# A change to a kernel

A Trainium2 kernel in raw Bass. Each change is traced through the code before it is run; then its result is given, and at the end why.

## The inputs

From the reference program:

~~~python
D_MODEL = 1024
BATCH = 1
SEQ = 256
DEPTH = 1
GRID_W = 64
CTX_LEN = 256
N_BRANCH = 3
BRANCH_WIDTH = D_MODEL // 2
POOL_WINDOWS = (2, 4, 8, 16)
POOL_GROUPS = len(POOL_WINDOWS)
POOL_GROUP_DIM = BRANCH_WIDTH // POOL_GROUPS
DIFF_HEAD_DIM = 64
DIFF_HEADS = BRANCH_WIDTH // (2 * DIFF_HEAD_DIM)
DIFF_V_DIM = 2 * DIFF_HEAD_DIM
DIFF_QK_WIDTH = DIFF_HEADS * 2 * DIFF_HEAD_DIM
DIFF_V_WIDTH = DIFF_HEADS * DIFF_V_DIM
ROPE_AXIS_FREQS = DIFF_HEAD_DIM // 4
ROPE_THETA = 10000.0
Q_BLOCK = 128
RWKV_HEAD = 64
RWKV_HEADS = BRANCH_WIDTH // RWKV_HEAD
RWKV_WIDTH = RWKV_HEADS * RWKV_HEAD
DECAY_LORA = 64
AAA_LORA = 64
GATE_LORA = 128
RWKV_SPLITS = (RWKV_WIDTH, RWKV_WIDTH, RWKV_WIDTH, 2 * DECAY_LORA, 2 * AAA_LORA, GATE_LORA)
RWKV_IN = 3 * RWKV_WIDTH + 2 * DECAY_LORA + 2 * AAA_LORA + GATE_LORA
IN_SPLITS = (BRANCH_WIDTH, DIFF_QK_WIDTH, DIFF_QK_WIDTH, DIFF_V_WIDTH, RWKV_IN, N_BRANCH * D_MODEL)
N_GROUPS = 4
EXPERTS_PER_GROUP = 8
TOP_K = 2
N_MOD = 6
def setup_inputs(seed=0):
    out = dict(first_inputs(seed))
    for name, value in second_inputs(seed + 1).items():
        if name != "x":
            out[name + "_2"] = value
    return out
def setup_inputs(seed=0):
    import zlib
    import numpy as np
    out = dict(_drawn_inputs(seed))
    spreads = {}
    factors = {'norm1_g': 2.801,
     'pool_scale': 2.903,
     'q_norm_g': 6.383,
     'k_norm_g': 5.819,
     'lambda_qk': 8.0,
     'subln_g': 4.424,
     'decay_w2': 4.473,
     'aaa_a2': 3.102,
     'k_k': 3.183,
     'gn_w': 6.814,
     'gn_b': 7.977,
     'mla_q_norm_2': 8.0,
     'mla_kv_norm_2': 8.0,
     'na_rel_bias_2': 28.394,
     'swa_sinks_2': 56.404}
    for name, (base, spread) in spreads.items():
        noise = np.random.default_rng([zlib.crc32(name.encode()), seed]).standard_normal(out[name].shape)
        drawn = base * np.exp(spread * noise) if base else spread * noise
        out[name] = jnp.asarray(drawn.astype(out[name].dtype))
    for name, factor in factors.items():
        out[name] = (out[name] * factor).astype(out[name].dtype)
    return out
~~~

## The kernel

This version passes the check below. Parts that the changes do not touch are left out, as marked.

~~~python
import math
from contextlib import ExitStack
import numpy as np
import concourse.bass as bass
from concourse import mybir
F32 = mybir.dt.float32
U32 = mybir.dt.uint32
I32 = mybir.dt.int32
ALU = mybir.AluOpType
ACT = mybir.ActivationFunctionType
AX = mybir.AxisListType.X
P = 128
D = 1024
KD = D // P
SEQ = 256
CTX = 256
# ... lines 17 to 36 left out
UPT = TILE // P
# ... lines 38 to 72 left out
        before = a < b if d == 0 else a > b
        upto = a <= b if d == 0 else a >= b
        after = a > b if d == 0 else a < b
# ... lines 76 to 101 left out
PARAM_WIDTHS = [
    ("c1", 16), ("c2", 16), ("b_ada", 96), ("mod_b0", 96), ("mod_b1", 96), ("norm1_g", 8), ("norm2_g", 8),
# ... lines 104 to 111 left out
N_ADA = 48 * KD
# ... lines 113 to 121 left out
ADA = N_ADA // UPT
N_TILES = PRE + POST
for _n in (N_ADA, N_QKVP, N_RW, N_MERGE, N_OUT, N_EVEN, N_FFN, N_ODD):
    assert _n % UPT == 0
# ... lines 126 to 130 left out
        self.full, self.back, self.chain = full, back, chain
# ... lines 132 to 151 left out
    def does(self, ins):
        ins.then_inc(self.chain, 1)
        self.n_chain += 1
        self.eng.wait_ge(self.chain, self.at("chain_" + self.name, self.n_chain))
    def signals(self, ins, name):
        sem = self.named(name)
        ins.then_inc(sem, 1)
        self.own[name] = self.own.get(name, 0) + 1
        self.eng.wait_ge(sem, self.at(name, self.own[name]))
def build(nc, dram, out):
    with ExitStack() as ctx:
# ... lines 163 to 165 left out
        def S(name):
            if name not in sems:
                sems[name] = ctx.enter_context(nc.semaphore(name))
            return sems[name]
# ... lines 170 to 176 left out
        mod2a = sb("mod2a", 96)
        mod2b = sb("mod2b", 96)
# ... lines 179 to 192 left out
        banks = [ctx.enter_context(nc.psum_tensor(f"bank{i}", [P, 512], F32)) for i in range(8)]
        H = Ht[:, :].rearrange("p (k t) -> p k t", k=KD)
        A = At[:, :].rearrange("p (k t) -> p k t", k=KD)
# ... lines 196 to 198 left out
        def Q(name, i=0, n=1):
            o, w = PARAM_AT[name]
            return par[:, o + i:o + i + n]
# ... lines 202 to 211 left out
        back = {n: S(f"{n}_gave_back") for n in ("act", "dve")}
# ... lines 213 to 227 left out
        cond2 = A[:, 4, 0:CTX].rearrange("p (k n) -> p k n", k=KD)
# ... lines 229 to 253 left out
        for d, spans in enumerate((((15360, 2048), (19456, 1280)), ((20736, 2048), (22784, 2560)))):
            o, o2 = spans[0][0], spans[1][0]
            SC[d] = dict(
# ... lines 257 to 312 left out
        qk_sq = region(ATT + 3072, 1024, "p (x t) -> p x t", x=2)
        rs2 = region(ATT, 1024, "p (x t) -> p x t", x=2)
        pads = [region(ATT + 1024 + 288 * x, 288) for x in range(4)]
        dstd = region(ATT + 5120, 1024, "p (h t) -> p h t", h=4)
        RKs = region(19456, 1024, "p (j t) -> p j t", j=4)
        bon = region(10240, 256)
        rtmp = region(ATT2, 256)
        cnt_c, swa_c = region(16640, 1024), region(5120, 512)
        def ktvt(d):
# ... lines 322 to 327 stand in the diff
                        nm=small[:, MX + 8 * (u % 4):MX + 8 * (u % 4) + 2],
                        den=small[:, MX + 8 * (u % 4) + 2:MX + 8 * (u % 4) + 4],
                        inv=small[:, MX + 8 * (u % 4) + 4:MX + 8 * (u % 4) + 6],
                        aux=small[:, MX + 8 * (u % 4) + 6:MX + 8 * (u % 4) + 8])
        def pair(u, base, qk, nk, pv, to, bias=None, sink=None, comb=False, need=()):
            return dict(work(u, base), qk=qk, nk=nk, pv=pv, out=to, bias=bias, sink=sink, comb=comb, need=need)
        HALF = (slice(0, 64), slice(64, 128))
        def diff_pairs():
            out = []
            for h in range(4):
                for qt in range(2):
                    qs = slice(qt * P, (qt + 1) * P)
                    out.append(pair(len(out), ATT, [(q_in[r, h, qs], k_in[r, h, :]) for r in HALF], T,
                                    [lambda x, h=h: v_in[:, x, h * P:(h + 1) * P]], w1a[:, h, qs], comb=True))
            return out
# ... lines 343 to 383 left out
        def _(pe):
            st = {"n": 0, "rr": 0, "unit": 0, "loop": None, "banks": 8, "full": full, "back": back, "ring": ring_full, "free": tile_free}
            gave = {"act": 0, "dve": 0}
# ... lines 387 to 400 left out
            def done(j, last):
# ... lines 402 to 404 left out
                gave[reader] += 1
                last_user[b] = (reader, gave[reader])
                reads[reader].append((banks[b], st["n"]))
            def drained(*who):
                for w in who or ("act", "dve"):
                    if gave[w]:
                        pe.wait_ge(st["back"][w], at("back_" + w, gave[w]))
            def unit(n=1):
                u = st["unit"]
                t, o = divmod(u, UPT)
                assert o + n <= UPT
# ... lines 416 to 430 left out
            def modulation_out():
                pe.wait_ge(back["act"], st["rows"])
                j = job("dve")
                for c in range(4):
                    last = nc.tensor.transpose(banks[j[0]][:, c * P:(c + 1) * P], rs_t[:, c * P:(c + 1) * P], ident)
                done(j, last)
            def modulation(x, of, cond, flush=True):
                if x and x % KD == 0 and flush:
                    modulation_out()
                if x == of:
                    return
                k = x % KD
                if k == 0:
                    st["mod"] = job("act", own=True)
                b = banks[st["mod"][0]]
                ws = unit(UPT)
                for g in range(4):
                    last = mm(b[32 * g:32 * g + 32, :], cond[:, k, :], ws[:, g * 512:(g + 1) * 512],
                              k == 0, k == KD - 1)
                if k < KD - 1:
                    last.then_inc(full, 1)
                    st["n"] += 1
                else:
                    done(st["mod"], last)
                    st["rows"] = gave["act"]
            def transposes_in(src, cols, name):
                marks[name] = dict(gave)
# ... lines 458 to 464 left out
            def norm(name, sq, cols):
                marks[name] = dict(gave)
# ... lines 467 to 481 left out
                marks["spread_" + name] = gave["dve"]
# ... lines 483 to 487 left out
                        if normed and m == 0:
                            pe.wait_ge(S("normed_" + normed), k + 1)
                        last = mm(banks[j[0]][:, 0:n], unit(), A[:, k, cols], k == 0, k == KD - 1)
                    done(j, last)
            def project_tok(reader, src=A):
                w = [unit(4) for _ in range(KD)]
                st["free"][-2] = st["free"][-1] = st["n"] + 4
                for i in range(4):
                    j = job(reader)
# ... lines 497 to 503 stand in the diff
                for u in range(n + 3):
                    if u < n:
                        it = pairs[u]
                        for sem, count in it["need"]:
                            pe.wait_ge(S(sem), count)
                        js = [job("act"), job("act")]
                        last = [None, None]
                        for c in range(0, it["nk"], SEQ):
                            for x in range(2):
                                l, r = it["qk"][x]
                                biased = it["bias"] is not None and c == CTX
                                last[x] = mm(banks[js[x][0]][:, c:c + SEQ], l, r[:, c:c + SEQ], True, not biased)
                        if it["bias"] is not None:
                            for x in range(2):
                                o, far = it["bias"][x]
                                last[x] = mm(banks[js[x][0]][:, o:o + far.shape[1]], ident, far, False, True)
                        for x in range(2):
                            done(js[x], last[x])
                        scored[name].append(([reads["act"][-2], reads["act"][-1]], gave["act"]))
                    if 0 <= u - 2 < n:
                        it = pairs[u - 2]
                        for x in range(len(it["pv"])):
                            pe.wait_ge(S("prob_" + name), len(it["pv"]) * (u - 2) + x + 1)
                            j = job("act")
                            for c in range(it["nk"] // P):
                                last = nc.tensor.transpose(banks[j[0]][:, c * P:(c + 1) * P],
                                                           it["p"][x][:, c * P:(c + 1) * P], ident)
                            done(j, last)
                        turned[u - 2] = gave["act"]
                    if 0 <= u - 3 < n:
                        it = pairs[u - 3]
                        pe.wait_ge(back["act"], turned[u - 3])
                        j = job("dve")
                        nk = it["nk"] // P
                        rows = HALF if len(it["pv"]) == 2 else (slice(0, P),)
                        for c in range(nk):
                            for x in range(len(it["pv"])):
# ... lines 541 to 546 stand in the diff
                    j = job("dve")
                    for k in range(KD):
                        last = mm(banks[j[0]][:, 0:n], unit(), src(k), k == 0, k == KD - 1)
                    done(j, last)
            def ffn(n, name, normed):
                marks[name] = dict(gave)
                for f in range(FT):
                    for reader in ("act", "dve"):
                        j = job(reader)
                        for k in range(KD):
# ... lines 557 to 561 left out
                marks["res_" + name] = dict(gave)
# ... lines 563 to 571 left out
            pe.wait_ge(S("silu_c"), 1)
            st["banks"] = 7
            for x in range(KD):
                modulation(x, ADA, cond1)
            modulation_out()
            st["banks"] = 8
            pe.wait_ge(S("tables_in"), 16)
            marks["proj1"] = dict(gave)
# ... lines 580 to 591 left out
            marks["qk_rooted"], marks["keys_rooted"] = rooted, keys_rooted
# ... lines 593 to 599 left out
            for x in range(8):
# ... lines 601 to 605 left out
                rooted.append(gave["act"])
                for y in (KD + 2 * x, KD + 2 * x + 1):
                    modulation(y, ADA, cond1, flush=y > KD)
# ... lines 609 to 611 left out
                j = job("dve")
                last = mm(banks[j[0]][:, 0:SEQ], C("perm64"), src, True, True)
                done(j, last)
                if x >= 4:
                    jt = x - 4
                    pe.wait_ge(S("kk_sq"), jt + 1)
                    j = job("act")
                    last = mm(banks[j[0]][:, :], blk, e1 if jt % 2 == 0 else e2, True, True)
                    done(j, last)
# ... lines 621 to 635 stand in the diff
            marks["lora"] = dict(gave)
            for x in range(8):
                d, jt = divmod(x, 4)
                for wname, src in (("w2", u_w), ("a2", u_a)):
                    j = job("act")
                    last = mm(banks[j[0]][:, :], sw1[wname][64 * d:64 * d + 64, jt * P:(jt + 1) * P],
                              src[64 * d:64 * d + 64, :], True, True)
                    done(j, last)
            for jt in range(4):
# ... lines 645 to 662 stand in the diff
                two = 128 if lat else 64
                def ar(d, jt, c):
                    x = 4 * d + jt
                    return ARL[:, x, c - 4, :] if lat else ARC[:, x, c, :]
                tk = lambda c: slice(c * CH, (c + 1) * CH)
                ready = {}
                marks["step", step] = dict(gave)
                for d in range(2):
                    c = cs[d]
# ... lines 672 to 689 left out
                    ready[d] = dict(gave)
                for level in range(5):
                    for d in range(2):
# ... lines 693 to 695 left out
                        if level > 0:
# ... lines 697 to 700 left out
                            done(j, last)
                        if level < 4:
                            j = job("act")
                            b = banks[j[0]][:, :].rearrange("p (j n) -> p j n", j=4)
                            for jt in range(4):
                                mk = w["BM"][:, jt, 0:64] if level == 0 else w["MA"][:, jt, 0:64]
                                ak = w["Ad"][:, jt, :] if level == 0 else w["MA"][:, jt, 64:128]
                                if level < 3:
                                    quad(b[:, jt, 0:64], ak, mk)
# ... lines 710 to 717 stand in the diff
                    j = job("act")
                    b = banks[j[0]][:, :].rearrange("p (j n) -> p j n", j=4)
                    for jt in range(4):
                        quad(b[:, jt, 0:64], w["Ao"][:, jt, :], w["Pt"][:, jt, :])
                        last = quad(b[:, jt, 64:128], w["Pt"][:, jt, :], id2)
                    done(j, last)
                    ready[d] = dict(gave)
                for d in range(2):
                    w = SC[d]
                    pe.wait_ge(back["act"], ready[d]["act"])
                    j = job("dve")
                    b = banks[j[0]][:, 0:256].rearrange("p (j n) -> p j n", j=4)
                    for jt in range(4):
# ... lines 731 to 737 stand in the diff
                    if step:
                        pe.wait_ge(S("state_ready"), 2 * (step - 1) + d + 1)
                    j = job("act")
                    b = banks[j[0]][:, 0:256].rearrange("p (j n) -> p j n", j=4)
                    for jt in range(4):
                        for hh in range(2):
                            h = slice(64 * hh, 64 * hh + 64)
                            if step:
                                mm(b[h, jt, :], ar(d, jt, c)[h, 0:64], w["state"][h, jt, :], True, False)
                            last = mm(b[h, jt, :], w["KM"][h, jt, 0:64], w["vt"][h, jt, :], not step, True)
                    done(j, last)
                    ready_x[d] = gave["act"]
                for d in range(2):
# ... lines 751 to 758 left out
                    ready_u[d] = gave["act"]
                for d in range(2):
# ... lines 761 to 769 left out
                                mm(b[h, jt, :], w["BM"][h, jt, 64:128], w["Uu"][h, jt, :], False, False)
                                last = mm(b[h, jt, :], w["KM"][h, jt, 64:128], w["vt"][h, jt, :], False, True)
                        done(j, last)
                    if step < NCH - 1:
                        j = job("dve")
                        b = banks[j[0]][:, 0:256].rearrange("p (j n) -> p j n", j=4)
                        for jt in range(4):
                            for hh in range(2):
                                h = slice(64 * hh, 64 * hh + 64)
# ... lines 779 to 786 stand in the diff
                b = banks[j[0]][:, :].rearrange("p (j c n) -> p j c n", j=2, c=4)
                for j2 in range(2):
                    for c in range(4):
                        last = quad(b[:, j2, c, :], ysum[:, c, 2 * half + j2, :], id2)
                done(j, last)
            for jt in range(4):
                j = job("dve")
                last = mm(banks[j[0]][:, 0:SEQ], blk, rk_t[:, jt, :], True, True)
                done(j, last)
            phase(3)
            marks["merge"] = dict(gave)
# ... lines 798 to 874 left out
            marks["gathered"] = dict(gave)
            drained()
            n_rounds = rounds(pe)
            outer = (dict(st), dict(gave))
            st.update(n=PER["n"], unit=0, rr=0, full=full_x, back=back_x, ring=ring_x, free=free_x)
            gave.update(act=PER["act"], dve=PER["dve"])
            for x, who in enumerate(ORDER):
                last_user[x % 8] = (who, ORDER[:x + 1].count(who))
            with nc.tensor.Fori(0, n_rounds) as it:
# ... lines 884 to 897 left out
                marks["expert"] = dict(gave)
                drained("act")
                two_experts("act", hte, 2)
                pe.wait_ge(st["back"]["dve"], at("back_dve", marks["expert"]["dve"]))
                scatter(0)
                two_experts("dve", hte, 2)
                product = gave["dve"]
# ... lines 905 to 910 left out
                turned = gave["act"]
# ... lines 912 to 921 left out
            assert st["n"] == 2 * PER["n"] and len(free_x) == BODY
            assert all(gave[w] == 2 * PER[w] for w in gave)
            st.update(outer[0])
            gave.update(outer[1])
# ... lines 926 to 942 left out
            marks["proj2"] = dict(gave)
# ... lines 944 to 948 left out
            marks["mla"] = dict(gave)
# ... lines 950 to 968 left out
            up = dict(gave)
# ... lines 970 to 984 left out
            attention("even", even_pairs())
# ... lines 986 to 990 left out
            marks["proj3"] = dict(gave)
# ... lines 992 to 1009 left out
            attention("swa", swa_pairs())
# ... lines 1011 to 1023 left out
            assert st["unit"] == N_TILES * UPT, (st["unit"] / UPT, N_TILES)
        @block.scalar
        def _(act):
# ... lines 1027 to 1034 left out
            def norm(name, sq, cols, after=None, lead=0):
                n = cols.stop - cols.start
                for k in range(KD):
                    if after:
                        act.wait_ge(back["dve"], marks[after]["dve"] + k + 1)
# ... lines 1040 to 1042 left out
            def modulate(name, cols, shift):
                for k in range(KD):
                    if name != "n1" and k < KD - 1:
                        act.wait_ge(S("scaled_" + name), k + 1)
                    elif name != "n1":
                        act.wait_ge(back["dve"], marks["spread_" + name])
                    for x in ((0, 1) if cols.start == 0 else (0,)):
                        seg = LAT if x == 0 else slice(0, CTX)
                        sc = coef[:, 2 * k + x:2 * k + x + 1] if shift is not None else Q("final_norm", k)
                        bias = shift[:, 2 * k + x:2 * k + x + 1] if shift is not None else 0.0
                        ins = f(A[:, k, seg], A[:, k, seg], ACT.Identity, bias=bias, scale=sc)
                        if x == 1 or cols.start != 0:
                            a.signals(ins, "normed_" + name)
            def copies(n, dst, scale=1.0):
                for x in range(n):
                    b = a.take()
                    o = dst(x)
                    a.given(f(o, view(b, o), ACT.Copy, scale=scale))
            def view(b, o):
                n = o.free_size()
                v = b[:, 0:n]
# ... lines 1064 to 1070 stand in the diff
                        it = pairs[u]
                        for x in range(2):
                            act.wait_ge(S("max_" + name), 2 * u + x + 1)
                            if x == 0 and it["sink"] is not None:
                                f(it["aux"], it["aux"], ACT.Exp)
                            b = a.take()
                            a.given(f(it["p"][x][:, 0:it["nk"]], b[:, 0:it["nk"]], ACT.Exp, bias=it["nm"][:, x:x + 1],
                                      accum_out=it["den"][:, x:x + 1]))
                    if 0 <= u - 2 < n:
                        it = pairs[u - 2]
# ... lines 1081 to 1089 stand in the diff
                    a.given(f(rs_t[:, :], b[:, :], ACT.Copy))
            copies(KD, lambda k: H[:, k, :])
            act.wait_ge(back["act"], a.n_back)
            norm("n1", sq_t, slice(0, T))
            act.dma_start(sw[:, 0:SW1_W], dram["sw1"]).then_inc(S("small_in"), 16)
            act.dma_start(region(16640, 1280), dram["cnt"]).then_inc(S("counts_in"), 16)
            act.wait_ge(back["dve"], marks["spread_n1"])
            modulation(KD - 1)
            act.wait_ge(S("coef_n1"), 1)
            modulate("n1", slice(0, T), mod1[:, 0:16])
# ... lines 1100 to 1105 left out
            for x in range(8):
# ... lines 1107 to 1110 left out
                act.wait_ge(back["act"], a.n_back)
                a.signals(f(qk_sq[:, x % 2, 0:n], src, ACT.Square), "qk_sq")
                b = a.take()
                a.gives(f(rs2[:, x % 2, 0:n], b[:, 0:n], ACT.Sqrt, bias=eps_c[:, 2:3] if x < 4 else eps_c[:, 0:1],
                          scale=1.0 if x < 4 else 1.0 / 64))
                modulation(KD + 2 * x + 1)
                if x >= 4:
                    jt = x - 4
                    if jt >= 2:
# ... lines 1120 to 1127 stand in the diff
                a.gives(f(dstd[:, h, :], b[:, 0:SEQ], ACT.Sqrt,
                          bias=eps_c[:, 0:1], scale=1.0 / P))
            barrier(a, "", 1)
# ... lines 1131 to 1138 stand in the diff
                    a.given(f(dst[:, x, :], b[:, :], ACT.Sigmoid, bias=Q(bias, x)))
            for jt in range(4):
                b = a.take()
                a.given(f(g_out[:, jt, :], b[:, 0:SEQ], ACT.Copy))
            for x in range(8):
                act.wait_ge(S("cumulated"), x + 1)
                f(dch[:, x, :], tots[:, x, :], ACT.Exp, scale=LOG_DECAY)
                f(e1, cumt, ACT.Exp, scale=LOG_DECAY)
                f(e2, e4, ACT.Exp, scale=LOG_DECAY)
                a.signals(f(e3, cumt, ACT.Exp, scale=-LOG_DECAY), "exps")
# ... lines 1149 to 1155 stand in the diff
                    a.given(f(ktvt(d), b[:, :], ACT.Copy))
                for level in range(4):
                    for d in range(2):
# ... lines 1159 to 1170 stand in the diff
                        a.given(f(SC[d][key], b, ACT.Copy))
            act.wait_ge(S("y_var"), 1)
            a.signals(f(small[:, GNC:GNC + 16], small[:, GNC:GNC + 16], ACT.Sqrt, bias=eps_c[:, 1:2], scale=1.0 / 64),
                      "y_std")
            barrier(a, "", 3)
            for i in range(3 * KD):
                if i >= 6:
                    act.wait_ge(S("branch_mixed"), i - 5)
                b = a.take()
# ... lines 1180 to 1200 left out
            with nc.scalar.Fori(0, n_rounds) as it:
                a.it, a.step = it, {"full": PER["n"], "back_act": PER["act"], "back_dve": PER["dve"]}
                b = a.take()
                a.given(f(sgl, b[:, :], ACT.Silu))
# ... lines 1205 to 1221 left out
            modulate("n3", slice(0, T), mod2a[:, 0:16])
# ... lines 1223 to 1244 left out
            attention("even", even_pairs())
            barrier(a, "", 9)
            norm("n4", sq_b, slice(0, T), after="res_n4")
            modulate("n4", slice(0, T), mod2a[:, 48:64])
            def ffn(n, name):
                for g in range(FT):
                    if g >= 2:
                        act.wait_ge(back["dve"], marks[name]["dve"] + g - 1)
                    b = a.take()
                    a.given(f(sgf[:, g % 2, 0:n], b[:, 0:n], ACT.Silu))
# ... lines 1255 to 1257 left out
            modulate("n5", slice(0, T), mod2b[:, 0:16])
# ... lines 1259 to 1262 left out
            attention("swa", swa_pairs())
            norm("n6", sq_b, LAT, after="res_n6")
            modulate("n6", LAT, mod2b[:, 48:64])
# ... lines 1266 to 1276 left out
        def _(dve):
# ... lines 1278 to 1288 left out
            def modulation(x, m, bias):
                if x and x % KD == 0:
                    g = slice(32 * (x // KD - 1), 32 * (x // KD))
                    b = v.take()[:, :].rearrange("p (c g r) -> p c g r", c=4, g=4)[:, :, :, 0:2]
                    mv_, bv = (z[:, g].rearrange("p (g c x) -> p c g x", c=4, g=4) for z in (m, bias))
                    v.given(tt(mv_, b, bv, ADD))
            def norm(name, cols, m, part, g=None):
# ... lines 1296 to 1305 left out
                dve.wait_ge(back["act"], marks[name]["act"] + 1)
# ... lines 1307 to 1309 left out
                if late:
                    for k in range(KD):
                        ins = tt(A[:, k, cols], H[:, k, cols], spread[:, 0:n], MUL)
                    v.gives(ins)
                    modulation(KD, mod1, Q("b_ada", 0, 96))
                    dve.wait_ge(back["dve"], v.n_back)
                    coefficients()
                    v.signals(V.memset(small[:, LM + 5:LM + 6], 0.0), "coef_n1")
                    return
                for k in range(KD):
                    ins = tt(A[:, k, cols], H[:, k, cols], spread[:, 0:n], MUL)
                    if k < KD - 1:
# ... lines 1322 to 1334 stand in the diff
                        for x, (b, count) in enumerate(scored[name][u][0]):
                            dve.wait_ge(full, count)
                            ins = V.tensor_reduce(nm[:, x:x + 1], b[:, 0:nk], AX, MAX, negate=True)
                            if it["sink"] is None:
                                ins.then_inc(S("max_" + name), 1)
                        if it["sink"] is not None:
                            of = lambda z: z.rearrange("p (g j) -> p j g", g=2)[:, it["sink"], :]
                            v.does(ins)
                            v.does(tt(nm, nm, of(negsink), ALU.min))
                            tt(it["aux"], nm, of(negsink), SUB).then_inc(S("max_" + name), 2)
                    if 0 <= u - 1 < n:
                        it = pairs[u - 1]
                        nk, p, inv = it["nk"], it["p"], it["inv"]
                        dve.wait_ge(back["act"], scored[name][u - 1][1])
                        if it["sink"] is not None:
                            v.does(tt(it["den"], it["den"], it["aux"], ADD))
                        v.does(V.reciprocal(inv, it["den"]))
                        if it["comb"]:
                            v.does(tt(inv[:, 1:2], inv[:, 1:2], neglam, MUL))
                            v.does(ts(p[1], p[1], inv[:, 1:2], None, MUL))
                            stt(out=p[0], in0=p[0], scalar=inv[:, 0:1], in1=p[1], op0=MUL, op1=ADD)\
                                .then_inc(S("prob_" + name), 1)
                        else:
                            for x in range(2):
                                ts(p[x][:, 0:nk], p[x][:, 0:nk], inv[:, x:x + 1], None, MUL)\
                                    .then_inc(S("prob_" + name), 1)
                dve.wait_ge(back["dve"], v.n_back)
# ... lines 1362 to 1369 left out
            norm("n1", slice(0, T), mod1, 1, Q("norm1_g", 0, 8))
# ... lines 1371 to 1374 left out
            for g, w in enumerate(POOL_WINDOWS):
                dve.wait_ge(back["act"], marks["proj1"]["act"] + g + 1)
# ... lines 1377 to 1391 left out
            for g in range(4):
                b = v.take()
                v.given(ts(pool_out[:, g, :], b[:, 0:SEQ], Q("pool_scale", g), None, MUL))
# ... lines 1395 to 1402 left out
            v.does(tt(c0t, Q("mu0", 0, 15), Q("mu1", 0, 15), ADD))
            v.does(ts(c0t, c0t, -1.0, 1.0, MUL, ADD))
            def keys_squared(jt):
                e = e1 if jt % 2 == 0 else e2
                v.does(ts(KK[:, jt, :], u_k[:, jt, :], Q("k_k", jt), None, MUL))
                v.signals(tt(e, KK[:, jt, :], KK[:, jt, :], MUL), "kk_sq")
            def unit_keys(jt):
                dve.wait_ge(back["act"], marks["keys_rooted"][jt])
# ... lines 1411 to 1414 left out
            def shift(m):
# ... lines 1416 to 1426 left out
                v.does(stt(out=ds[:, :, 1:SEQ], in0=ss[:, :, 0:SEQ - 1], scalar=Q("mu0", m), in1=ds[:, :, 1:SEQ],
                           op0=MUL, op1=ADD))
                v.gives(stt(out=ds[:, :, 0:SEQ - 1], in0=ss[:, :, 1:SEQ], scalar=Q("mu1", m),
                            in1=ds[:, :, 0:SEQ - 1], op0=MUL, op1=ADD))
            for x in range(8):
# ... lines 1432 to 1435 left out
                dve.wait_ge(back["act"], marks["qk_rooted"][x])
                v.does(V.reciprocal(r, r))
                v.signals(stt(out=src, in0=src, scalar=Q("q_norm_g" if x < 4 else "k_norm_g"), in1=r,
                              op0=MUL, op1=MUL), "qk_normed")
                if x == 4:
                    modulation(2 * KD, mod1, Q("b_ada", 0, 96))
                if x >= 4:
                    keys_squared(x - 4)
                shift(2 * x)
                rotate(lat, C("cos64"), C("sin64"), pads[2][:, 0:SEQ], "rotated")
                if x >= 5:
                    unit_keys(x - 5)
                if 2 * x + 1 < NRW:
# ... lines 1449 to 1464 stand in the diff
                r = RKs[:, jt, :]
                v.does(tt(r, AG[:, jt, LAT], AG[:, 4 + jt, LAT], ADD))
                v.does(ts(r, r, Q("k_a", jt), oneka[:, jt:jt + 1], MUL, ADD))
                v.does(ts(r, r, oneka[:, jt:jt + 1], None, ADD))
                v.does(tt(r, r, u_k[:, jt, LAT], MUL))
                v.does(stt(out=r, in0=r, scalar=Q("r_k", jt), in1=u_r[:, jt, :], op0=MUL, op1=MUL))
            for x in range(8):
                d, jt = divmod(x, 4)
                lw, ag = LW[:, x, :], AG[:, x, :]
# ... lines 1474 to 1482 left out
                v.does(ts(lw, ag, Q("k_a", jt), oneka[:, jt:jt + 1], MUL, ADD))
                v.does(tt(lw, lw, u_k[:, jt, :], MUL))
                v.does(tt(ag, ag, KK[:, jt, :], MUL))
                dve.wait_ge(S("exps"), x + 1)
                kk = KK[:, jt, :].rearrange("p (c n) -> p c n", c=NCH)
                ee = e2.rearrange("p (c n) -> p c n", c=NCH)
                stt(out=ARC[:, x, :, :], in0=ee[:, 0:4, :], scalar=-1.0, in1=kk[:, 0:4, :], op0=MUL, op1=MUL)
                stt(out=ARL[:, x, :, 0:64], in0=ee[:, 4:8, :], scalar=-1.0, in1=kk[:, 4:8, :], op0=MUL, op1=MUL)
                tt(ARL[:, x, :, 64:128], e1[:, LAT].rearrange("p (c n) -> p c n", c=4),
                   u_r[:, jt, :].rearrange("p (c n) -> p c n", c=4), MUL)
# ... lines 1493 to 1509 stand in the diff
                two = 128 if lat else 64
                bc = lambda mk: mk.unsqueeze(1).broadcast_to((P, 4, mk.shape[1]))
                j4 = lambda b, n=512: b[:, 0:n].rearrange("p (j n) -> p j n", j=4)
                for d in range(2):
                    w = SC[d]
                    b = v.take()
                    v.gives(tt(w["BM"][:, :, 0:two], j4(b)[:, :, 0:two], bc(C(f"mB{d}")[:, 0:two]), MUL))
                    tt(w["Pt"], w["BM"][:, :, 0:64], bc(C("eye64")), ADD)
                    b = v.take()
                    v.given(tt(w["KM"][:, :, 0:two], j4(b)[:, :, 0:two], bc(C(f"mK{d}")[:, 0:two]), MUL))
                    b = v.take()
                    tt(w["Ad"], j4(b, 256), bc(C(f"mA{d}")[:, 0:64]), MUL)
                    tt(w["Ao"], j4(b, 256), bc(C(f"mA{d}")[:, 64:128]), MUL)
                    v.given(V.tensor_copy(w["bt"], b[:, 256:512].rearrange("p (j n) -> p j n", j=4)))
                dve.wait_ge(back["dve"], v.n_back)
                for level in range(1, 6):
# ... lines 1526 to 1533 stand in the diff
                        b = v.take()
                        y = ysum[:, c - 4, :, :]
                        if step < 6:
                            v.gives(V.tensor_copy(y, j4(b, 256)))
                        else:
                            v.gives(tt(y, y, j4(b, 256), ADD))
                    if step < NCH - 1:
                        b = v.take()
                        dd = dch[:, 4 * d:4 * d + 4, c].unsqueeze(2).broadcast_to((P, 4, 64))
                        if step:
                            v.gives(tt(w["state"], w["state"], j4(b, 256), ADD))
                            v.signals(tt(w["state"], w["state"], dd, MUL), "state_ready")
# ... lines 1546 to 1552 stand in the diff
            v.does(V.tensor_reduce(mean, y16, AX, ADD))
            v.does(ts(mean, mean, 1.0 / 64, None, MUL))
            v.does(tt(y16, y16, b16(mean), SUB))
            v.does(tt(ysq, y16, y16, MUL))
            v.signals(V.tensor_reduce(var, ysq, AX, ADD), "y_var")
            dve.wait_ge(S("y_std"), 1)
            v.does(V.reciprocal(var, var))
            v.signals(tt(y16, y16, b16(var), MUL), "y_normed")
            for half in range(2):
                b = v.take()[:, :].rearrange("p (j t) -> p j t", j=2)
                for x in range(2):
                    jt = 2 * half + x
                    ins = ts(rwo[:, jt, :], b[:, x, :], Q("gn_w", jt), Q("gn_b", jt), MUL, ADD)
# ... lines 1566 to 1572 left out
            for m in range(KD):
                for n in range(3):
                    i = 3 * m + n
                    b = v.take()
                    dve.wait_ge(back["act"], marks["merge"]["act"] + i + 1)
# ... lines 1578 to 1600 left out
            norm("n2", LAT, mod1, 4, Q("norm2_g", 0, 8))
# ... lines 1602 to 1689 left out
            dve.wait_ge(back["act"], marks["gathered"]["act"])
# ... lines 1691 to 1698 left out
            with nc.vector.Fori(0, n_rounds) as it:
# ... lines 1700 to 1704 left out
                dve.wait_ge(back_x["act"], v.at("back_act", marks["expert"]["act"] + 1))
# ... lines 1706 to 1727 left out
            norm("n3", slice(0, T), mod2a, 1)
# ... lines 1729 to 1733 left out
            dve.wait_ge(back["act"], marks["mla"]["act"] + 1)
            v.does(V.reciprocal(rq[:, :], rq[:, :]))
            for x in range(2):
                v.signals(stt(out=pq[:, x, :], in0=pq[:, x, :], scalar=Q("mla_q_norm", x), in1=rq[:, :],
                              op0=MUL, op1=MUL), "mla_normed")
            dve.wait_ge(back["act"], marks["mla"]["act"] + 2)
            v.does(V.reciprocal(rk, rk))
            v.signals(stt(out=ckv, in0=ckv, scalar=Q("mla_kv_norm"), in1=rk, op0=MUL, op1=MUL), "mla_normed")
# ... lines 1742 to 1752 left out
            attention("even", even_pairs())
            barrier(v, "", 9)
            residual(mod2a, 2, slice(0, T))
            norm("n4", slice(0, T), mod2a, 4)
            def ffn(n, name, m):
                for g in range(FT):
                    b = v.take()
                    dve.wait_ge(back["act"], marks[name]["act"] + g + 1)
                    v.given(tt(hid[:, g, 0:n], sgf[:, g % 2, 0:n], b[:, 0:n], MUL))
                residual(m, 5, slice(T - n, T))
            ffn(T, "f0", mod2a)
            norm("n5", slice(0, T), mod2b, 1)
            dve.wait_ge(back["act"], marks["proj3"]["act"] + 10)
            for x in range(9):
                rotate(okk[:, LAT] if x == 8 else oq[:, x, :], C("cos64"), C("sin64"), rtmp)
            v.does(ts(negsink, Q("sinks", 0, 16), -1.0, None, MUL))
            barrier(v, "", 10)
            attention("swa", swa_pairs())
            residual(mod2b, 2, LAT)
            norm("n6", LAT, mod2b, 4)
            ffn(SEQ, "f1", mod2b)
# ... lines 1774 to 1801 left out
def pack(inputs):
# ... lines 1803 to 1820 left out
    ada = slabs(g["w_ada"][0]).reshape(ADA, UPT, P, P)
# ... lines 1822 to 1843 left out
    assert stream.shape[0] == n * UPT
# ... lines 1845 to 1848 left out
    par = {
        "c1": two(g["c"], g["c_ctx"]), "c2": two(g["c_2"], g["c_ctx_2"]), "b_ada": two(g["b_ada"], g["b_ada"]),
        "mod_b0": two(g["mod_b_2"][0], g["mod_b_2"][0]), "mod_b1": two(g["mod_b_2"][1], g["mod_b_2"][1]),
# ... lines 1852 to 1894 left out
~~~

## The check

Each version is built for the chip and then run in the instruction-level simulator with its race detector on. The run must end, and the outputs must be finite and agree with the reference within bounds. A version can fail by a data race, a semaphore race, a deadlock, NaN or inf, wrong values, a read of memory that it has not written, or a refusal by the build. The simulator fills memory that was never written with NaN and refuses most reads of bytes that still belong to an earlier tile.

## Change 1, to the kernel above

~~~diff
--- before.py
+++ after.py
@@ -322,6 +322,11 @@
             o = 19456 if d == 0 else 22784
             return region(o + 256, 512)
         marks = {}
+        with_diff, with_norm = (1, 2, 1, 1, 1, 1, 1, 1, 1, 2, 2), (3, 3, 2, 2)
+        assert sum(with_diff) + sum(with_norm) == ADA
+        def tiles_of(i):
+            steps = with_diff + with_norm
+            return range(sum(steps[:i]), sum(steps[:i + 1]))
         def work(u, base):
             at = lambda o: [region(base + o + 512 * i, 512) for i in range(2)]
             return dict(p=at(1024 * (u % 3)), t=at(3072 + 1024 * (u % 2)),
@@ -497,7 +502,7 @@
                     for k in range(KD):
                         last = mm(banks[j[0]][:, :], src[:, k, i * P:(i + 1) * P], w[k], k == 0, k == KD - 1)
                     done(j, last)
-            def attention(name, pairs):
+            def attention(name, pairs, between=lambda u: None):
                 n = len(pairs)
                 turned = {}
                 scored[name] = []
@@ -541,6 +546,7 @@
                                 last = mm(banks[j[0]][rows[x], 0:P], it["pv"][x](c), it["t"][x][:, c * P:(c + 1) * P],
                                           c == 0, c == nk - 1)
                         done(j, last)
+                    between(u)
             def out_proj(src, n, name):
                 marks[name] = dict(gave)
                 for m in range(KD):
@@ -621,15 +627,22 @@
                     keys_rooted.append(gave["act"])
                 rwkv_tile(2 * x + 1)
             modulation_out()
-            st["banks"] = 8
             pe.wait_ge(S("rotated"), 8)
-            attention("diff", diff_pairs())
-            marks["diffnorm"] = dict(gave)
+            def second_slab(i):
+                if i == 0:
+                    pe.wait_ge(S("silu_c2"), 1)
+                for y in tiles_of(i):
+                    modulation(y, ADA, cond2)
+            attention("diff", diff_pairs(), second_slab)
+            marks["diffnorm"] = {}
             for h in range(4):
+                second_slab(len(with_diff) + h)
+                marks["diffnorm"][h] = dict(gave)
                 pe.wait_ge(S("diff_sq"), h + 1)
                 j = job("act")
                 last = mm(banks[j[0]][:, 0:SEQ], ones, w1b[:, h, :], True, True)
                 done(j, last)
+            modulation_out()
             phase(1)
             drained("dve")
             pe.wait_ge(S("lora_in"), 2)
@@ -645,18 +658,15 @@
                 j = job("act")
                 last = mm(banks[j[0]][:, 0:SEQ], sw1["g2"][:, jt * P:(jt + 1) * P], u_g, True, True)
                 done(j, last)
-            st["banks"] = 7
-            pe.wait_ge(S("silu_c"), 2)
-            for x in range(ADA):
-                modulation(x, 2 * ADA, cond2)
+            for x in range(ADA + 1):
+                modulation(x, ADA, cond2)
             phase(2)
+            st["banks"] = 8
             def quad(o, l, r, start=True, stop=True):
                 for hh in range(2):
                     h = slice(64 * hh, 64 * hh + 64)
                     last = mm(o[h], l[h], r[h], start, stop)
                 return last
-            later = iter(range(ADA, 2 * ADA + 1))
-            modulate_later = lambda: modulation(next(later), 2 * ADA, cond2)
             for step in range(NCH):
                 lat = step >= NCH // 2
                 cs = [step, (3 - step) if not lat else (NCH - 1 - (step - 4))]
@@ -710,8 +720,6 @@
                                 last = quad(b[:, jt, 64:128], mk, ak)
                             done(j, last)
                         ready[d] = dict(gave)
-                    if level % 2:
-                        modulate_later()
                 for d in range(2):
                     w = SC[d]
                     pe.wait_ge(back["dve"], ready[d]["dve"])
@@ -731,7 +739,6 @@
                         last = quad(b[:, jt, :], w["MA"][:, jt, 64:128], w["MA"][:, jt, 0:64])
                     done(j, last)
                     ready[d] = dict(gave)
-                modulate_later()
                 ready_x, ready_u = {}, {}
                 for d in range(2):
                     w, c = SC[d], cs[d]
@@ -779,8 +786,6 @@
                                 mm(b[h, jt, :], w["bt"][h, jt, :], w["Uu"][h, jt, :], True, False)
                                 last = mm(b[h, jt, :], w["kt"][h, jt, :], w["vt"][h, jt, :], False, True)
                         done(j, last)
-            modulate_later()
-            st["banks"] = 8
             pe.wait_ge(S("y_normed"), 1)
             for half in range(2):
                 j = job("dve")
@@ -1064,7 +1069,7 @@
                 if len(o.shape) == 3:
                     v = v.rearrange("p (a b) -> p a b", b=o.shape[2])
                 return v
-            def attention(name, pairs):
+            def attention(name, pairs, between=lambda u: None):
                 n = len(pairs)
                 for u in range(n + 2):
                     if u < n:
@@ -1081,9 +1086,11 @@
                         for x in range(len(it["pv"])):
                             b = a.take()
                             a.given(f(it["t"][x][:, 0:it["nk"]], b[:, 0:it["nk"]], ACT.Copy))
+                    between(u)
             act.wait_ge(S("eps_set"), 1)
             c_of = lambda n: Q(n, 0, 16).rearrange("p (k x) -> p k x", x=2)
             a.signals(f(cond1[:, :, 0:2], c_of("c1"), ACT.Silu), "silu_c")
+            f(Q("c2", 0, 16), Q("c2", 0, 16), ACT.Silu).then_inc(S("second_silu"), 1)
             def modulation(x):
                 if x % KD == KD - 1:
                     b = a.take()
@@ -1120,8 +1127,13 @@
                         act.wait_ge(S("kk_unit"), jt - 1)
                     b = a.take()
                     a.given(f(e3 if jt % 2 == 0 else e4, b[:, :], ACT.Sqrt))
-            attention("diff", diff_pairs())
+            def second_slab(i):
+                for y in tiles_of(i):
+                    modulation(y)
+            attention("diff", diff_pairs(), second_slab)
+            second_slab(len(with_diff) - 1)
             for h in range(4):
+                second_slab(len(with_diff) + h)
                 act.wait_ge(S("diff_evac"), 1)
                 a.signals(f(w1b[:, h, :], w1a[:, h, :], ACT.Square), "diff_sq")
                 b = a.take()
@@ -1131,8 +1143,6 @@
             act.wait_ge(S("shifted"), 1)
             a.signals(f(u_w, u_w, ACT.Tanh), "lora_in")
             a.signals(f(u_g, u_g, ACT.Sigmoid), "lora_in")
-            act.wait_ge(S("cond_cleared"), 1)
-            a.signals(f(cond2[:, :, 0:2], c_of("c2"), ACT.Silu), "silu_c")
             for x in range(8):
                 for dst, bias in ((LW, "w0"), (AG, "a0")):
                     b = a.take()
@@ -1149,7 +1159,6 @@
                 if x in (2, 5, 7):
                     modulation(KD - 1)
             barrier(a, "", 2)
-            later = iter(range(ADA, 2 * ADA))
             for step in range(NCH):
                 for d in range(2):
                     b = a.take()
@@ -1159,12 +1168,9 @@
                         b = a.take()[:, :].rearrange("p (j n) -> p j n", j=4)
                         lo = 0 if level < 3 else 64
                         a.given(f(SC[d]["MA"][:, :, lo:128], b[:, :, lo:128], ACT.Copy))
-                    if level % 2:
-                        modulation(next(later))
                 for d in range(2):
                     b = a.take()[:, :].rearrange("p (j n) -> p j n", j=4)
                     a.given(f(SC[d]["MA"], b, ACT.Copy))
-                modulation(next(later))
                 for key in ("X", "Uu"):
                     for d in range(2):
                         b = a.take()[:, 0:256].rearrange("p (j n) -> p j n", j=4)
@@ -1322,13 +1328,14 @@
                         ins.then_inc(S("scaled_" + name), 1)
                     else:
                         v.given(ins)
-            def attention(name, pairs):
+            def attention(name, pairs, between=lambda u: None):
                 n = len(pairs)
                 for u in range(n + 4):
                     if 0 <= u - 4 < n:
                         it = pairs[u - 4]
                         b = v.take()
                         v.given(V.tensor_copy(it["out"], b[:, 0:P]))
+                    between(u - 1)
                     if u < n:
                         it = pairs[u]
                         nk, nm = it["nk"], it["nm"]
@@ -1449,16 +1456,23 @@
                     shift(2 * x + 1)
             modulation(ADA, mod1, Q("b_ada", 0, 96))
             unit_keys(3)
-            attention("diff", diff_pairs())
+            v.does(V.memset(cond2, 0.0))
+            dve.wait_ge(S("second_silu"), 1)
+            v.signals(V.tensor_copy(cond2[:, :, 0:2], Q("c2", 0, 16).rearrange("p (k x) -> p k x", x=2)), "silu_c2")
+            def second_slab(i):
+                for y in tiles_of(i) if i >= 0 else ():
+                    modulation(y, mod2a, Q("mod_b0", 0, 96))
+            attention("diff", diff_pairs(), second_slab)
             v.signals(V.memset(small[:, LM + 5:LM + 6], 0.0), "diff_evac")
             for h in range(4):
-                dve.wait_ge(back["act"], marks["diffnorm"]["act"] + h + 1)
+                second_slab(len(with_diff) + h)
+                dve.wait_ge(back["act"], marks["diffnorm"][h]["act"] + 1)
                 v.does(V.reciprocal(dstd[:, h, :], dstd[:, h, :]))
                 v.does(ts(dstd[:, h, :], dstd[:, h, :], Q("subln_g"), 1 - LAM_INIT, MUL, MUL))
                 v.does(tt(att_out[:, h, :], w1a[:, h, :], dstd[:, h, :], MUL))
+            modulation(ADA, mod2a, Q("mod_b0", 0, 96))
             barrier(v, "", 1)
             v.signals(V.memset(small[:, LM + 5:LM + 6], 0.0), "shifted")
-            v.signals(V.memset(cond2, 0.0), "cond_cleared")
             v.does(ts(oneka, Q("k_a", 0, 4), -1.0, 1.0, MUL, ADD))
             dve.wait_ge(back["act"], marks["lora"]["act"] + 16)
             for jt in range(4):
@@ -1493,17 +1507,11 @@
                 tt(ag, ag, e3, MUL)
                 v.does(tt(lw, lw, e3, MUL))
                 if x in (3, 6):
-                    modulation(KD * (x // 3), mod2a, Q("mod_b0", 0, 96))
+                    modulation(KD * (x // 3), mod2b, Q("mod_b1", 0, 96))
+            modulation(ADA, mod2b, Q("mod_b1", 0, 96))
             for jt in range(4):
                 v.does(V.tensor_copy(rk_t[:, jt, :], RKs[:, jt, :]))
             barrier(v, "", 2)
-            later = iter(range(ADA, 2 * ADA + 1))
-            def modulate_later():
-                x = next(later)
-                if x <= ADA:
-                    modulation(x, mod2a, Q("mod_b0", 0, 96))
-                else:
-                    modulation(x - ADA, mod2b, Q("mod_b1", 0, 96))
             for step in range(NCH):
                 lat = step >= NCH // 2
                 cs = [step, (3 - step) if not lat else (NCH - 1 - (step - 4))]
@@ -1526,8 +1534,6 @@
                     for d in range(2):
                         b = v.take()
                         v.gives(tt(SC[d]["Pt"], SC[d]["Pt"], j4(b, 256), ADD))
-                    if level % 2:
-                        modulate_later()
                 for d in range(2):
                     w, c = SC[d], cs[d]
                     if lat:
@@ -1546,7 +1552,6 @@
                         else:
                             v.gives(V.tensor_copy(w["state"], j4(b, 256)))
                             v.signals(tt(w["state"], w["state"], dd, MUL), "state_ready")
-            modulate_later()
             y16 = sw[:, 0:1024].rearrange("p (x n) -> p x n", x=16)
             mean, var = small[:, GNC + 16:GNC + 32], small[:, GNC:GNC + 16]
             b16 = lambda z: z.unsqueeze(2).broadcast_to((P, 16, 64))
~~~

### Trace

1. Hunks in order.
 - Schedule tuples and `tiles_of(i)`, build-time only.
 - Tensor `attention` gains `between(u)` at the end of each trip.
 - Tensor side drops `st["banks"] = 8` before the "diff" attention, runs 24 modulation tiles on `cond2` during attention and diffnorm, stores `marks["diffnorm"]` per head and adds a closing `modulation_out()`.
 - The lora phase now runs `range(ADA + 1)` with `of=ADA`; `st["banks"] = 8` moves after `phase(2)`; every `modulate_later` in the scan goes.
 - Scalar: in-place Silu on `Q("c2")` with `second_silu`, `second_slab` calls, the old cond2 Silu and its wait removed, scan modulations removed.
 - Vector: `between(u - 1)`, `cond2` cleared and filled before attention with `silu_c2`, `mod2a` filled in attention/diffnorm, `mod2b` in the lora loop, scan calls removed.

2. Schedule sizes. `N_ADA = 48 * KD` = 384. Modulation uses `unit(UPT)` as four slices of 512 columns, so UPT = 16 and ADA = 24. `with_diff` sums to 14 over 11 entries and `with_norm` to 10, so the assert holds. Tiles by step: 0:{0}, 1:{1,2}, 2:{3}, 3:{4}, 4:{5}, 5:{6}, 6:{7}, 7:{8}, 8:{9}, 9:{10,11}, 10:{12,13}; heads: {14,15,16}, {17,18,19}, {20,21}, {22,23}.

3. Does each engine cover all 11 steps? `diff_pairs` gives n = 8. Tensor runs `range(n + 3)`, so u = 0..10. Scalar runs `range(n + 2)`, so 0..9, then `second_slab(len(with_diff) - 1)` = 10. Vector runs `range(n + 4)` with `between(u - 1)`, so -1..10, and `if i >= 0 else ()` empties the first. All agree.

4. Does the take order match the job order? Scalar: in trip u the tensor side issues two score jobs, the transposes of u-2, then modulation; the reader entry is appended in `done`, so a modulation bank joins the list at tile 7, 15 or 23 and not when the bank is opened. Scalar trip 6 takes exp 6 twice, copies pair 4, then tile 7, in the same order. Tiles 15 and 23 precede the norm jobs of heads 0 and 3 on both sides.

5. Vector order: tensor trip 7 issues the pv of pair 4, then `modulation_out` at tile 8. Vector trip 8 takes the output of pair 4 (`u - 4`), then `between(7)` takes at x = 8. Tile 16 falls in head 0 on both, and the closing `modulation_out()` meets `modulation(ADA, mod2a, ...)`. Slices of `mod2a` are 0:32, 32:64, 64:96. The orders agree.

6. Can trips 6 to 8 wait in a circle? `modulation_out` in tensor trip 7 needs scalar's copy of tile 7, in scalar trip 6. That needs `max_diff` up to 14, from vector trip 6, which has consumed only tensor trip 5. Vector trip 8 waits for tensor trip 7, which needs probabilities of pair 5 only. No cycle.

7. Seven banks: by trip 7 the shared jobs run s6a s6b t p s7a s7b t p m. Seven places back from m is s6b, drained by scalar's exp of pair 6, which step 6 already reaches. In trips 4 to 7 the pv of trip u reuses a score bank of u-1, needing vector trip u-1, tensor trip u-2 and the scores of tensor trip u-1. No blocked slot. That the count is 7 on entry, and which bank `own=True` picks, is in left-out lines; the removed restoration to 8 fits 7 on entry.

8. Diffnorm. Vector signals `diff_evac` before `second_slab(11)`. Scalar first takes tile 15, whose matmuls need no `diff_sq`, then waits for `diff_evac`. Tensor flushes at tile 16 after that copy, records `marks["diffnorm"][0]`, and only then waits for `diff_sq`. At head 3 tile 23's `done` precedes the mark, so `["act"] + 1` is exactly the norm's Sqrt. Each head's mark is therefore right.

9. Who writes `cond2` before its first read? Vector: memset with `v.does`, `wait_ge(S("second_silu"), 1)`, then a copy with shape [P, 8, 2] signalled as `silu_c2`. Tensor waits `silu_c2` at step 0. Scalar's Silu on `c2` follows the same parameter readiness as the `c1` read. Columns 2..31 are zero from the memset. The operands are legal SBUF ones.

10. Is the memory of `cond2`, `A[:, 4, 0:CTX]`, still read when cleared? The rwkv tiles read `A[:, k, cols]`. Vector has just run `modulation(ADA, mod1, ...)`, taking the transposes issued after the last rwkv tile; the Trainium skill states matmuls complete in program order, so those reads are finished. Later occupants: the old kernel already held `cond2` there from barrier 1 through the scan. The newly covered window is attention and diffnorm, whose newly written outputs are `w1a`, `w1b`, `att_out`, `dstd` and the p/t work. `dstd` and p/t are regions at ATT, also used (`rs2`, `qk_sq`) while A was live; where `w1a` and `w1b` lie is left out. The same gap holds for `rs_t`.

11. `rs_t` reuse: scalar writes it for tile 15 after taking a count raised later than the tile 8 transposes on the in-order tensor queue. Tile 23 after tile 16 likewise. The first write at tile 7 follows the mod1 flush, whose transposes precede it on that queue. No write overtakes a read.

12. Third slab. Tensor x = 0..24: flushes at 8, 16, 24, then `x == of` returns before opening a bank. Scalar takes at x = 2, 5, 7 of its exps. Vector takes at x = 3 (8), x = 6 (16), and `modulation(ADA, mod2b, ...)` after the loop. Does vector at x = 3 hold up the exp scalar needs? The tile-7 copy is after scalar's x = 2, fed by `cumulated` 3, already issued. At x = 6 the tile-15 copy is after x = 5; the last is after x = 7. No cycle.

13. Weights: neither the diff attention, diffnorm, lora nor scan code printed here consumes `unit()` other than for modulation, so the 48 tiles are still consumed consecutively, and pack needs no change. The first 24 go to `mod2a` with `mod_b0`, the rest to `mod2b` with `mod_b1`, as before. Tile alignment at the start is unchanged.

14. Removed scan code: tensor made 3 calls per step for 8 steps plus one, 25; scalar 24, vector 25. All are gone, and scan waits use `gave` recorded at trace time. The removed `silu_c` count 2 had its tensor wait removed too, and `cond_cleared` lost both sides. No orphan wait remains.

15. Weighing: counts, orders, flushes and waits agree on all three engines. The riskiest new access is the early memset of `cond2`; the take of `modulation(ADA, mod1, ...)` closes it against A's readers, with the placement of `w1a`, `w1b` and `rs_t` unseen. The forecast is a pass.

Verdict before the run: it passes the check (chance of passing: 80 in 100).

### Result

The version passed the check. It also gave the right result on a Trainium2 chip.

## Why change 1 passed

A near version deadlocked:

~~~text
DeadlockException: Deadlock detected!
simulate(): machine quiescent with 29 timeline(s) still parked — deadlock:
  core 0 I-11561: parked on SemWait { wait: SyncWait { sync_type: semaphore, id: 103, ant_name: Some("act_gave_back"), wait_mode: sem_ge_imm, wait_value: Some(87), wait_reg: None }, receive_overhead_ns: 7 }
  core 0 I-14081: parked on SemWait { wait: SyncWait { sync_type: semaphore, id: 100, ant_name: Some("product_complete"), wait_mode: sem_ge_imm, wait_value: Some(176), wait_reg: None }, receive_overhead_ns: 0 }
[cut]
~~~

From that version to this one:

~~~diff
--- before.py
+++ after.py
@@ -1471,4 +1471,5 @@
                 v.does(ts(dstd[:, h, :], dstd[:, h, :], Q("subln_g"), 1 - LAM_INIT, MUL, MUL))
                 v.does(tt(att_out[:, h, :], w1a[:, h, :], dstd[:, h, :], MUL))
+            modulation(ADA, mod2a, Q("mod_b0", 0, 96))
             barrier(v, "", 1)
             v.signals(V.memset(small[:, LM + 5:LM + 6], 0.0), "shifted")
~~~

The easiest break is the pairing of Tensor jobs with Vector takes. After the four norm heads, Tensor issues a closing `modulation_out()`, a `job("dve")` holding the transposes of tiles 16 to 23. Then, after `phase(1)`, it runs `drained("dve")`, which waits until every such job has been given back. Vector answers with `modulation(ADA, mod2a, Q("mod_b0", 0, 96))` before `barrier(v, "", 1)`: at x = 24 it takes the bank, fills columns 64:96 of `mod2a` and gives it back.

The near version lacks only that Vector line. By the code, Tensor then stays at `drained("dve")`, so the lora products are never issued. Vector goes on to `dve.wait_ge(back["act"], marks["lora"]["act"] + 16)`, and Scalar waits for a lora product. The message fits: the wait on `act_gave_back` for 87 is likely Vector's lora wait. It does not name the lines, and any entry for Tensor is cut.

The deciding rule comes from the code: each job for a reader needs one matching take and give-back before a drain that counts it.

The trace in hindsight. The forecast was right. Step 5 decided it: "the closing `modulation_out()` meets `modulation(ADA, mod2a, ...)`", the very line the near version lacks; the drain that makes it fatal was not mentioned.

Step 6 is false in "vector trip 6, which has consumed only tensor trip 5": Vector trip 6 takes the output of pair 2 from Tensor trip 5, but its `tensor_reduce` also waits for the scores of pair 6 from Tensor trip 6. Those scores precede tile 7, so no cycle follows.

Steps 7 and 10 left the bank count on entry and the places of `w1a`, `w1b` and `rs_t` to left-out lines; the passing run met no fault there.

To carry over. When modulation work moves between phases of this kernel, match each Tensor `job("dve")`, the closing flush included, with a Vector take before the next `drained("dve")`.
